# A change to a kernel

A Trainium2 kernel in raw Bass. Each change is traced through the code before it is run; then its result is given, and at the end why.

## The inputs

From the reference program:

~~~python
D_MODEL = 1024
BATCH = 1
SEQ = 1024
DEPTH = 2
DEC_BATCH = 8
DEC_SEQ = 8
PAST_LEN = 8192
PAGE_SIZE = 128
N_EVEN = (DEPTH + 1) // 2
N_ODD = DEPTH // 2
HEAD_DIM = 64
SB_HEADS = 8
SB_WIDTH = SB_HEADS * HEAD_DIM
SB_BLOCK = 128
SSM_WIDTH = D_MODEL // 2
SSM_GROUP = 16
SSM_GROUPS = SSM_WIDTH // SSM_GROUP
SSM_STATE = 64
DIL_PATTERNS = ((128, 1), (512, 4), (2048, 16))
DIL_HEADS = 4
DIL_WIDTH = DIL_HEADS * HEAD_DIM
DIL_BLOCK = 128
ML_HEADS = 4
ML_HEAD_DIM = 128
ML_WIDTH = ML_HEADS * ML_HEAD_DIM
ML_CHUNK = 64
D_FF = 4 * D_MODEL
ROPE_THETA = 10000.0
LN_EPS = 1e-5
DN_ALPHA = (2 * DEPTH) ** 0.25
DN_BETA = (8 * DEPTH) ** -0.25
EVEN_IN = 3 * SB_WIDTH + SSM_WIDTH
EVEN_OUT = SB_WIDTH + SSM_WIDTH
ODD_IN = 3 * len(DIL_PATTERNS) * DIL_WIDTH + 4 * ML_WIDTH + 2 * ML_HEADS
ODD_OUT = DIL_WIDTH + ML_WIDTH
kernel_name = "hybrid_sb_s5_dilated_mlstm_step"
~~~

The reference program's inputs, by name, type and shape:

~~~text
x_prompt: float32 [1, 1024, 1024]
x_sample: float32 [8, 8, 1024]
cache_sb_kv: float32 [1, 640, 128, 2, 8, 64]
state_ssm: float32 [1, 8, 2, 32, 64]
cache_dil0_kv: float32 [1, 8, 128, 2, 4, 64]
cache_dil1_kv: float32 [1, 8, 512, 2, 4, 64]
cache_dil2_kv: float32 [1, 8, 2048, 2, 4, 64]
state_mlstm_c: float32 [1, 8, 4, 128, 128]
state_mlstm_n: float32 [1, 8, 4, 128]
state_mlstm_m: float32 [1, 8, 4]
page_table: int32 [8, 64]
w_in_even: float32 [1, 1024, 2048]
w_out_even: float32 [1, 1024, 1024]
sb_bias: float32 [1, 8]
ssm_lambda_re: float32 [1, 32, 64]
ssm_lambda_im: float32 [1, 32, 64]
ssm_log_dt: float32 [1, 32]
ssm_b_re: float32 [1, 32, 64, 16]
ssm_b_im: float32 [1, 32, 64, 16]
ssm_c_re: float32 [1, 32, 16, 64]
ssm_c_im: float32 [1, 32, 16, 64]
ssm_d: float32 [1, 32, 16]
ssm_w_glu: float32 [1, 512, 512]
w_in_odd: float32 [1, 1024, 4360]
w_out_odd: float32 [1, 768, 1024]
mlstm_b_if: float32 [1, 2, 4]
ln_mix_g: float32 [2, 1024]
ln_mix_b: float32 [2, 1024]
ln_ffn_g: float32 [2, 1024]
ln_ffn_b: float32 [2, 1024]
ffn_w1: float32 [2, 1024, 4096]
ffn_w2: float32 [2, 4096, 1024]
~~~

## The kernel

This version passes the check below. Parts that the changes do not touch are left out, as marked.

~~~python
from contextlib import ExitStack
import numpy as np
import concourse.bass as bass
import concourse.mybir as mybir
F32 = mybir.dt.float32
I32 = mybir.dt.int32
F32R = mybir.dt.float32r
ALU = mybir.AluOpType
ACT = mybir.ActivationFunctionType
AX = mybir.AxisListType
P = 128
SEQ = 1024
DB, DS = 8, 8
NSMP = DB * DS
NT = SEQ + NSMP
# ... lines 16 to 31 left out
class Kernel:
    def __init__(self, nc, io, ctx):
        self.nc, self.io, self.ctx = nc, io, ctx
# ... lines 35 to 42 left out
    def new_xT(self, name, ctx):
        self.xT_at = next_left(self.nc)
        self.xT = ctx.enter_context(self.nc.sbuf_tensor(name, [P, KD, NT], F32))
    def high_xT(self, name):
        return self.nc.alloc_sbuf_tensor_at(name, [P, KD, NT], F32R, offset=self.xT_at)
    def sem(self, name):
        self.sems.append(self.nc.alloc_semaphore(name))
        return self.sems[-1]
    def late_sem(self, name, value):
        sem = self.nc.alloc_semaphore(name)
        self.late.append((sem, value))
        return sem
    def next_stage(self):
        self.nc.clear_and_free_semaphores(self.sems)
        self.sems = []
        self.nc.all_engine_barrier()
class HighWeights:
    def __init__(self, raw_at, first, second):
        self.raw_at, self.pieces = raw_at, (first, second)
    def part(self, k):
# ... lines 63 to 65 left out
    def __init__(self, K, name, shape, source, side="right", at=None):
        self.K, self.source, self.ctx = K, source, ExitStack()
# ... lines 68 to 79 left out
def load_exp_and_ln(nc):
    nc.scalar.add_instruction(mybir.InstLoadActFuncSet(name=nc.get_next_instruction_name(), act_func_set_id=EXP_AND_LN,
                                                       engine=mybir.EngineType.Activation, ins=[], outs=[]))
class Chain:
    def __init__(self, eng, sem, base=0):
        self.eng, self.sem, self.n, self.base = eng, sem, 0, base
    def __call__(self, ins):
        self.n += 1
        ins.then_inc(self.sem, 1)
        self.eng.wait_ge(self.sem, self.base + self.n)
# ... lines 90 to 93 left out
def turn_and_project(K, T, xH, xL, qT_at, uT_at, I, space):
    nc, io = K.nc, K.io
    w_in = io["w_in_even"][0].rearrange("(k p) n -> p k n", p=P)
    RING, PIECES, NB = 4, 4, 6
    PK = KD // PIECES
    with ExitStack() as ctx:
        sb = lambda name, shape, dt=F32: ctx.enter_context(nc.sbuf_tensor("pe_" + name, shape, dt))
        at = lambda name, offset, dt: nc.alloc_sbuf_tensor_at("pe_" + name, [P, KD, HALF], dt, offset=offset)
# ... lines 102 to 178 left out
        with nc.Block() as block:
            @block.sync
            def _(sp):
# ... lines 182 to 189 left out
                def store(t, kind):
                    r = rows_of(t)
                    rows = (io["sb_kv_prompt"][0, 0, t * P:(t + 1) * P] if t < TT - 1
# ... lines 193 to 294 left out
        self.K = K
# ... lines 296 to 307 left out
        io = self.K.io
        sp.dma_start(self.table[:, :], io["page_table"].rearrange("b n -> (b n)").rearrange("(a n) -> a n", a=1)).then_inc(self.table_loaded, 16)
        for c, b, at, src in row_blocks():
# ... lines 311 to 315 left out
        for c, b, at, src in row_blocks():
# ... lines 317 to 342 left out
def stick_both(K, T, I, factors):
    nc, io = K.nc, K.io
    blocks = prompt_blocks()
    NB, NU, CH = len(blocks), 2 * len(blocks), PIECE * P
    with ExitStack() as ctx:
        sb = lambda name, shape, dt=F32: ctx.enter_context(nc.sbuf_tensor("ss_" + name, shape, dt))
        more = sb("kv", [P, LOOSE, 4, 2 * HW])
        I.kv = [K.x[:, 0:4, :], K.x[:, 4:8, :]] + [more[:, i] for i in range(LOOSE)]
# ... lines 351 to 360 left out
        pair = om[:, 0, :]
# ... lines 362 to 371 left out
        S = {n: K.sem("ss_" + n) for n in (
            "set", "qbd", "zn", "dve", "wn", "wnt", "wntc", "pvn", "newacc", "k_turned", "logits",
            "share", "kept", "summed", "weights", "w_turned", "wT_ready", "pv_done", "om", "sel", "out", "znc", "nkept", "nsh")}
# ... lines 375 to 793 left out
class SpaceInputs:
    def __init__(self, K, ctx):
        self.K = K
# ... lines 797 to 799 left out
        self.loaded = K.nc.alloc_semaphore("s5i_ld")
    LOADS = 7
    def load(self, sp):
        io, ld = self.K.io, self.loaded
        flat = lambda n: io[n][0].rearrange("g p -> (g p)").rearrange("(j p) -> p j", p=P)
        with self.K.nc.allow_non_contiguous_dma(reason="small"):
# ... lines 806 to 815 left out
        self.K, self.I = K, I
# ... lines 817 to 829 left out
        io = self.K.io
        with self.K.nc.allow_non_contiguous_dma(reason="small"):
# ... lines 832 to 873 left out
        a.activation(m8, lrdt, ACT.Exp, scale=float(LC)).then_inc(self.mag_set, 1)
# ... lines 875 to 974 left out
def state_space(K, T, I, F):
    nc, io = K.nc, K.io
    uT = T["uT"]
    K.sems.extend([I.loaded, F.c_loaded, F.h0_loaded])
    with ExitStack() as ctx:
# ... lines 980 to 998 left out
        W = LC * SJ * SC
# ... lines 1000 to 1002 left out
        G = [g.rearrange("p (r n) -> p r n", r=2) for g in (work[:, 0, 0:2 * QUARTER * NCH],
                                                            cpad[:, :, :, :].rearrange("p r j c -> p (r j c)"))]
# ... lines 1005 to 1007 left out
        S = {n: K.sem("s5_" + n) for n in ("padz", "kz", "caz", "own",
                                           "cturn", "cS", "hturn", "h0", "wturn", "bT", "kd", "KT", "xd", "xc", "cat", "ca",
                                           "tapped", "rin", "pin", "scan", "pback", "Hset", "Hn", "yd", "yc", "lastr", "fin", "fturn", "osem", "sto")}
# ... lines 1011 to 1253 left out
    nc, io = K.nc, K.io
# ... lines 1255 to 1316 left out
def project_and_norm(K, tag, weights, kt, residual, gain, bias, high_part, low, ahead, given=None, high_w=None):
    nc, io = K.nc, K.io
# ... lines 1319 to 1332 left out
        centred, scaled, normed, turned, high, split = (K.sem(f"{tag}_{n}") for n in ("cen", "scl", "nrm", "trn", "high", "low"))
# ... lines 1334 to 1517 left out
def feed_forward(K, tag, layer, xH, xL, first_w1, gain, bias, rows, behind=None):
    nc, io = K.nc, K.io
# ... lines 1520 to 1890 left out
WINDOWS = ((128, 1), (512, 4), (2048, 16))
DILH = 4
# ... lines 1893 to 1900 left out
    r, at = t * P // (SEQ // step), t * P % (SEQ // step)
    return slice(at * step + r, (at + P - 1) * step + r + 1, step)
class FirstGroup:
    def __init__(self, K, G, weights, ahead):
        self.K, self.G, self.weights, self.ahead = K, G, weights, ahead
# ... lines 1906 to 1920 left out
        K, G, nc = self.K, self.G, self.K.nc
        at = lambda name, shape, offset, dt=F32: nc.alloc_sbuf_tensor_at("dp_" + name, shape, dt, offset=offset)
# ... lines 1923 to 1946 left out
        G = self.G
        self.ahead.start(sp)
        for t, (part, dst) in self.stores.items():
# ... lines 1950 to 1990 left out
    def low_pieces(self, v, ks):
        for k in ks:
            v.wait_ge(self.w_high, k + 1)
            v.tensor_tensor(self.wl[:, k, :], self.w[:, k, :], self.wh[:, k, :].bitcast(F32), ALU.subtract).then_inc(self.w_split, 1)
# ... lines 1995 to 1997 left out
    def low_values(self, v):
        v.wait_ge(self.v_high, 1)
        v.tensor_tensor(self.wvl[:, :, :], self.wv[:, :, :], self.wvh[:, :, :].bitcast(F32), ALU.subtract).then_inc(self.v_split, 1)
    def low_tile(self, v, t):
        r = rows_of(t)
        v.wait_ge(self.x_high, t + 1)
        v.tensor_tensor(self.xl[t % 2][:, :, 0:r], self.given(t), self.xh[t % 2][:, :, 0:r].bitcast(F32), ALU.subtract).then_inc(self.x_split, 1)
# ... lines 2005 to 2047 left out
        G = self.G
# ... lines 2049 to 2058 left out
def dilated_both(K, G, g, weights, ahead):
    nc, io = K.nc, K.io
# ... lines 2061 to 2066 left out
    before = [tile_tokens(g - 1, t).start >= tile_step(g - 1) for t in range(NTL)]
    with ExitStack() as ctx:
# ... lines 2069 to 2087 left out
        ld, qk_done, v_done, products, rotated, v_copied, turned, copied, v_stored, q_kept = (
            K.sem(tag + n) for n in ("ld", "qk", "v", "ab", "rot", "vc", "trn", "cp", "vs", "qkp"))
        mask_ld, logits, z_ready, m_ready, exps, probs, lse_ready, w_turned, pT_ready, out_done, o_copied, l_turned, l_copied, dv, lg = (
            K.sem(tag + n) for n in ("mld", "lgt", "z", "m", "e", "p", "lse", "t", "pT", "o", "oc", "lt", "lc", "dv", "lg"))
# ... lines 2092 to 2109 left out
        with nc.Block() as block:
            @block.sync
            def _(sp):
                sp.dma_start(wv[:, :, :], w_in[:, :, 2 * DW:3 * DW]).then_inc(v_loaded, 16)
                sp.dma_start(rope[:, :, :, :], io["c_rope"][g]).then_inc(ld, 16)
# ... lines 2115 to 2117 left out
                for t in range(TT):
                    for part, dst in stores(t):
                        sp.wait_ge(rotated, t + 1)
                        sp.dma_start(dst[:, 0, :], qk[part, t % 2, DW:2 * DW]).then_inc(k_stored[t % 2], 16)
                        sp.wait_ge(v_copied, t + 1)
                        sp.dma_start(dst[:, 1, :], vd[part, t, :] if t < TT - 1 else vds[:, :]).then_inc(v_stored, 16)
# ... lines 2124 to 2208 left out
            def _(v):
# ... lines 2210 to 2220 left out
                def centre(u):
# ... lines 2222 to 2231 left out
                    v.sem_inc(m_ready, 1)
# ... lines 2233 to 2244 left out
                def low_tile(t):
                    r = rows_of(t)
                    v.wait_ge(x_high, t + 1)
                    v.tensor_tensor(xl[t % 2][:, :, 0:r], given(t), xh[t % 2][:, :, 0:r].bitcast(F32), ALU.subtract).then_inc(x_split, 1)
                low_tile(0)
                for k in range(KD):
                    v.wait_ge(w_high, k + 1)
                    v.tensor_tensor(wl[:, k, :], w[:, k, :], wh[:, k, :].bitcast(F32), ALU.subtract).then_inc(w_split, 1)
                for k in range(KD):
                    v.wait_ge(v_high, k + 1)
                    v.tensor_tensor(wvl[:, k, :], wv[:, k, :], wvh[k].bitcast(F32), ALU.subtract).then_inc(v_split, 1)
                v.wait_ge(mask_ld, 16)
                v.wait_ge(ld, 16)
# ... lines 2258 to 2284 left out
            def _(a):
# ... lines 2286 to 2300 left out
                def logarithm(u):
                    a.wait_ge(probs, u + 1)
                    a.activation(l[:, u % 2, :], l[:, u % 2, :], ACT.Ln).then_inc(lg, 1)
# ... lines 2304 to 2348 left out
        mm = pe.matmul(bank[:, 0:nn], w[:, k, at:at + P], xT[:, k, n0:n0 + nn], start=(k == 0), stop=(k == KD - 1))
    return mm
DECAYED = 3 + 1 + 3 + 1 + 2 + 3
def last_prompt_and_rows(K, G, weights, next_weights, first_keys):
    nc, io = K.nc, K.io
# ... lines 2354 to 2360 left out
    with ExitStack() as ctx:
# ... lines 2362 to 2365 left out
        m, sums, rl, lse = (sb(n, [P, ZN, DILH]) for n in ("m", "sums", "rl", "lse"))
# ... lines 2367 to 2369 left out
        mask_ld, logits, z_ready, m_ready, exps, probs, lse_ready, w_turned, pT_ready, out_done, o_copied, l_turned, l_copied, own, lg = (
            K.sem(tag + n) for n in ("mld", "lgt", "z", "m", "e", "p", "lse", "t", "pT", "o", "oc", "lt", "lc", "dv", "lg"))
        at = [K.x_at]
# ... lines 2373 to 2378 left out
        gs, before, end_m, ends, one, m_out, wo = (row(n, [MH, NSMP]) for n in ("gs", "bf", "em", "ends", "one", "mo", "wo"))
        R = row("R", [P, NT])
        ld, pe_s, dv, ac, st, zeroed = (K.sem("mr_" + n) for n in ("ld", "pe", "dv", "ac", "st", "zero"))
# ... lines 2382 to 2387 left out
        with nc.Block() as block:
            @block.sync
            def _(sp):
                sp.dma_start(mask[:, :], io["c_bandmask"][1]).then_inc(mask_ld, 16)
                sp.wait_ge(zeroed, 1)
                for a in range(2):
                    col = MC0 + 3 * MW + a * MH
                    sp.dma_start(wif[:, :, 32 * a:32 * a + MH], w_in[:, :, col:col + MH]).then_inc(ld, 16)
                with nc.allow_non_contiguous_dma(reason="a few elements"):
                    sp.dma_start(bif[:, :], io["mlstm_b_if"][0].rearrange("a h -> h a"), allow_slow_non_contiguous=True).then_inc(ld, 16)
                    sp.dma_start(before[:, NCK:NE], io["state_mlstm_m"][0].rearrange("b h -> h b"), allow_slow_non_contiguous=True).then_inc(ld, 16)
                    sp.dma_start(reset[:, :], io["c_reset"]).then_inc(ld, 16)
                    sp.dma_start(selh[:, :, :], io["c_selh"]).then_inc(ld, 16)
# ... lines 2401 to 2403 left out
                    sp.dma_start(io["mlstm_m_prompt"][0].rearrange("b h -> h b"), m_out[:, NCK - 1:NCK], allow_slow_non_contiguous=True).then_inc(ld, 16)
                    sp.dma_start(io["mlstm_m_sample"][0].rearrange("b h -> h b"), m_out[:, NCK:NE], allow_slow_non_contiguous=True).then_inc(ld, 16)
                    sp.dma_start(G["Mrow_kept"], Mrow[:, 0:SEQ]).then_inc(ld, 16)
                sp.wait_ge(ld, 16 * 9)
            @block.tensor
            def _(pe):
# ... lines 2410 to 2441 left out
                def gates():
                    pe.wait_ge(ld, 96)
# ... lines 2444 to 2448 left out
                def keys(j):
                    if j == 0:
                        pe.wait_ge(weights.ready, 16)
                    if j == 2:
                        pe.wait_ge(dv, dv_at["decayed"])
                    if j >= 1:
                        pe.wait_ge(keys_kept, j if j < 2 else j - 1)
                    keys_of_third(pe, key_bank(j), weights.w, P * (j // 3), K.xT, j % 3).then_inc(keys_done, 1)
# ... lines 2457 to 2481 left out
            def _(v):
                mine, step = Chain(v, own), Chain(v, dv)
                def centre(u):
# ... lines 2485 to 2494 left out
                    v.sem_inc(m_ready, 1)
# ... lines 2496 to 2506 left out
                def forget():
                    v.wait_ge(ld, 96)
# ... lines 2509 to 2528 left out
                def ends_of_chunks():
# ... lines 2530 to 2533 left out
                    v.sem_inc(st, 1)
# ... lines 2535 to 2568 left out
            def _(a):
# ... lines 2570 to 2576 left out
                def softplus():
                    a.wait_ge(dv, dv_at["capped"])
                    a.activation(l[:, :], l[:, :], ACT.Exp).then_inc(ac, 1)
                    a.wait_ge(ac, 1)
                    a.activation(l[:, :], l[:, :], ACT.Ln, bias=one[:, 0:1]).then_inc(ac, 1)
                def row_exponents():
                    a.wait_ge(dv, dv_at["rows"])
                    a.activation(R[0:MH, :], g_[:, :], ACT.Copy).then_inc(ac, 1)
                    a.activation(R[32:32 + MH, :], x[:, :], ACT.Exp).then_inc(ac, 1)
                    a.activation(R[64:64 + MH, :], l[:, :], ACT.Exp, scale=-1.0).then_inc(ac, 1)
                    a.activation(R[96:96 + MH, :], d0[:, :], ACT.Exp).then_inc(ac, 1)
                    a.activation(wo[:, 0:NE], wo[:, 0:NE], ACT.Exp).then_inc(ac, 1)
# ... lines 2589 to 2592 left out
                for t in range(NTL + 3):
# ... lines 2594 to 2604 left out
                    if 1 <= t <= NTL:
                        a.wait_ge(probs, t)
                        a.activation(sums[:, (t - 1) % ZN, :], sums[:, (t - 1) % ZN, :], ACT.Ln).then_inc(lg, 1)
# ... lines 2608 to 2622 left out
def dilated_combine(K, tag, oT, lse, cT, slices, beside=None):
    nc, io = K.nc, K.io
    ntok = cT.shape[2]
    with ExitStack() as ctx:
# ... lines 2627 to 2630 left out
        ld, dv, e_, wr, br, us, centred, summed, logs, normed = (
            K.sem(tag + n) for n in ("ld", "dv", "e", "wr", "br", "us", "cen", "sum", "log", "nrm"))
# ... lines 2633 to 2638 left out
        with nc.Block() as block:
# ... lines 2640 to 2644 left out
            def _(sp):
                if beside:
                    w_next.start(sp)
                for g in range(3):
                    sp.dma_start(sel[32 * g:32 * g + DILH, :, :], io["c_selpair"]).then_inc(ld, 16)
            @block.vector
            def _(v):
                step = Chain(v, dv)
                def centre(s):
# ... lines 2654 to 2656 left out
                    for g in range(3):
                        v.tensor_tensor(lse[g][:, n], lse[g][:, n], mx[:, n], ALU.subtract).then_inc(centred, 1)
# ... lines 2659 to 2663 left out
                def normalise(s):
                    n = tokens(s)
                    v.wait_ge(logs, s + 1)
                    for g in range(3):
                        v.tensor_tensor(lse[g][:, n], lse[g][:, n], mx[:, n], ALU.subtract).then_inc(normed, 1)
# ... lines 2669 to 2674 left out
                for i, (pair, n0, nn) in enumerate(units):
                    v.wait_ge(br, i + 1)
# ... lines 2677 to 2682 left out
                    v.sem_inc(us, 1)
            @block.scalar
            def _(a):
# ... lines 2686 to 2690 left out
                for s in range(NS):
                    for g in range(3):
                        a.wait_ge(centred, 3 * s + g + 1)
                        a.activation(ex[g][:, tokens(s)], lse[g][:, tokens(s)], ACT.Exp).then_inc(e_, 1)
                if beside:
                    keep_keys(0)
                for s in range(NS):
                    a.wait_ge(summed, s + 1)
                    a.activation(mx[:, tokens(s)], mx[:, tokens(s)], ACT.Ln).then_inc(logs, 1)
                if beside:
                    keep_keys(1)
                for s in range(NS):
                    for g in range(3):
                        a.wait_ge(normed, 3 * s + g + 1)
                        a.activation(w[32 * g:32 * g + DILH, tokens(s)], lse[g][:, tokens(s)], ACT.Exp).then_inc(wr, 1)
# ... lines 2706 to 2709 left out
            def _(pe):
                def keys(j):
# ... lines 2712 to 2715 left out
                    keys_of_third(pe, key_b[j % 2], w_keys.w, P * (j // 3), K.xT, j % 3).then_inc(keys_done, 1)
# ... lines 2717 to 2719 left out
                pe.wait_ge(ld, 48)
                for i, (pair, n0, nn) in enumerate(units):
                    if i >= 2:
                        pe.wait_ge(us, i - 1)
                    for g in range(3):
                        rows = slice(32 * g, 32 * g + DILH)
                        pe.wait_ge(wr, 3 * (i // 2) + g + 1)
                        mm = pe.matmul(banks[3 * (i % 2) + g][:, 0:nn], sel[rows, pair, :], w[rows, n0:n0 + nn], start=True, stop=True)
                    mm.then_inc(br, 1)
# ... lines 2729 to 2736 left out
def mlstm_project(K, G, first_slab):
    nc, io = K.nc, K.io
# ... lines 2739 to 2764 left out
    rows = [io[f"cache_dil{g}_kv"][0].rearrange("b (n r) s h d -> b n r s (h d)", r=WINDOWS[g][1]) for g in groups]
# ... lines 2766 to 2769 left out
    with ExitStack() as ctx:
# ... lines 2771 to 2783 left out
        pn, on = sb("pn", [NSMP, DILH, NSMP]), sb("on", [P, 2, NSMP])
# ... lines 2785 to 2801 left out
        q_out, mask_ld, mult, red, pv = (K.sem("mp_" + n) for n in ("qo", "mk", "mu", "red", "pv"))
        k_ld, q_ld = ([K.sem(f"mp_{n}{i}") for i in range(SETS)] for n in ("kl", "ql"))
        v_ld = [K.sem(f"mp_vl{i}") for i in range(2)]
        raw, centred, exps, scaled, logs, lse_set, turned, l_turned, probs, lse_out, new_out, new_kept, fin, dv = (
            K.sem("mp_" + n) for n in ("raw", "cen", "exp", "scl", "log", "lse", "trn", "ltr", "prb", "lo", "no", "nk", "fin", "dv"))
# ... lines 2807 to 2815 left out
        with nc.Block() as block:
            @block.sync
            def _(sp):
                def keys(n):
# ... lines 2820 to 2823 left out
                    sp.dma_start(kc[n % SETS][:, 0:c * DW].rearrange("p (c e) -> p c e", c=c), rows[g][b, :, 0:c, 0, :]).then_inc(k_ld[n % SETS], 16)
# ... lines 2825 to 2860 left out
            def _(pe):
# ... lines 2862 to 2926 left out
                def collect(g):
# ... lines 2928 to 2933 left out
                    for half in range(2):
                        for pair in range(2):
                            mm = pe.matmul(oT_b[:, pair, QUAD * half:QUAD * (half + 1)], om[:, half, pair * P:(pair + 1) * P], gather[:, :],
# ... lines 2937 to 2952 left out
            def _(a):
                load_exp_and_ln(nc)
                def copy(i):
# ... lines 2956 to 2962 left out
                    elif kind == "v":
                        a.activation(ve[0:r, f, 2 * half:2 * half + 2, 0:MD], b[0:r, 0:MSLAB].rearrange("p (h d) -> p h d", h=2),
                                     ACT.Copy).then_inc(copied, 1)
                    elif kind == "kn":
# ... lines 2967 to 2972 left out
                def exponents(g):
                    a.wait_ge(centred, g + 1)
                    for h in range(DILH):
                        ins = a.activation(z[:, h, :], z[:, h, :], ACT.Exp, accum_out=l[:, h:h + 1])
                    ins.then_inc(exps, 1)
                    a.wait_ge(scaled, g + 1)
                    a.activation(l[:, :], l[:, :], ACT.Ln).then_inc(logs, 1)
# ... lines 2980 to 2996 left out
                def keep_sums(g):
                    a.wait_ge(l_turned, g + 1)
                    a.activation(G["lseTs"][g][:, :], l_b, ACT.Copy).then_inc(lse_out, 1)
# ... lines 3000 to 3004 left out
                def load_near():
                    a.dma_start(vc[:, 1, :].rearrange("p (b e) -> p b e", b=DB), rows[0][:, :, 0, 1, :].rearrange("b n e -> n b e")).then_inc(v_ld[1], 16)
                def load_pair(pair):
                    c = per_class[1]
                    for i in range(2):
                        dst = vc[:, pair % 2, i * c * DW:(i + 1) * c * DW].rearrange("p (c e) -> p c e", c=c)
                        a.dma_start(dst, rows[1][2 * pair + i, :, 0:c, 1, :]).then_inc(v_ld[pair % 2], 16)
                def load_far(b):
                    a.dma_start(vc[:, b % 2, :].rearrange("p (c e) -> p c e", c=DS), rows[2][b, :, 0:DS, 1, :]).then_inc(v_ld[b % 2], 16)
                def load_behind(n):
# ... lines 3015 to 3017 left out
                    elif n in (5, 6):
                        load_pair(n - 3)
                    elif n in (7, 8):
# ... lines 3021 to 3044 left out
            def _(v):
                step = Chain(v, dv)
# ... lines 3047 to 3054 left out
                def centre(g):
# ... lines 3056 to 3064 left out
                    v.tensor_tensor(z[:, :, :], z[:, :, :], wide(m[:, :], NK), ALU.subtract).then_inc(centred, 1)
# ... lines 3066 to 3082 left out
                def finish(g):
                    v.wait_ge(gathered, g + 1)
                    v.wait_ge(new_kept, g + 1)
                    v.tensor_tensor(G["oTs"][g][:, :, :], on[:, :, :], oT_b, ALU.add).then_inc(fin, 1)
# ... lines 3087 to 3103 left out
def mlstm_states(K, G, ahead):
    nc, io = K.nc, K.io
# ... lines 3106 to 3108 left out
    W, L, RING = MD + 1, TT - 1, 4
# ... lines 3110 to 3115 left out
    with ExitStack() as ctx:
# ... lines 3117 to 3123 left out
        rows = lambda name, shape: ctx.enter_context(nc.sbuf_tensor("ms_" + name, shape, F32))
        sCT = rows("CT", [P, 2, DB, W])
        craw = nc.alloc_sbuf_tensor_at("ms_craw", [P, 2, DB, P], F32, offset=K.xT_at + 4 * 6 * NT)
        scs = nc.alloc_sbuf_tensor_at("ms_cs", [P, 2, DB, P], F32, offset=G["rows_at"])
        nraw, nT, nTo = rows("nraw", [DB * MH, P]), rows("nT", [P, DB, MH]), rows("nTo", [P, DB, MH])
# ... lines 3129 to 3134 stand in the diff
        su_b = [bank(f"ms_u{i}", [P, 3, W]) for i in range(2)]
        ss_b = sn_b[0:NSMP, 0:2 * NSMP].rearrange("p (a k) -> p a k", a=2)
        sv_b = sn_b[0:NSMP, 2 * NSMP:2 * NSMP + 2 * W].rearrange("p (a k) -> p a k", a=2)
        sh_b = sn_b[:, 2 * NSMP + 2 * W:3 * NSMP + 2 * W]
        nTo_b = sn_b[0:DB * MH, 2 * NSMP:2 * NSMP + P]
        ld, sc, ex, er, pr, nd, hr, ht, hc, kwr, ud, cu, dv, fin, c_done, c0 = (
            K.sem("mc_" + n) for n in ("ld", "sc", "ex", "er", "pr", "nd", "hr", "ht", "hc", "kw", "ud", "cu", "dv", "fin", "cd", "c0"))
        sto = K.late_sem("mc_sto", 48)
        n_scaled, masked, dil_kept, m_ld = K.sem("mc_nsc"), K.sem("mc_masked"), K.sem("mc_dk"), [K.sem(f"mc_m{c}") for c in range(RING)]
        s_ld, tin, cin, s_sc, ms_, s_ex, s_pr, s_nd, ur, s_hr, s_ht, s_hc, pre, to, co, s_sto, nin, kr, pd = (
            K.sem("ms_" + n) for n in ("ld", "tin", "cin", "sc", "ms", "ex", "pr", "nd", "ur", "hr", "ht", "hc", "pre",
# ... lines 3146 to 3151 stand in the diff
                def running(c):
                    if c >= RING:
                        sp.wait_ge(ex, MH * (c - RING + 1))
# ... lines 3155 to 3158 left out
                    sp.dma_start(craw[:, h % 2], io["state_mlstm_c"][0, :, h].rearrange("b v k -> v b k")).then_inc(cl[h % 2], 16)
                def keep(h):
                    sp.wait_ge(co, 2 * (h + 1))
# ... lines 3162 to 3167 stand in the diff
                sp.dma_start(bmask[:, :], io["c_bmask"]).then_inc(s_ld, 16)
                running(1)
                state(0)
# ... lines 3171 to 3173 left out
                sp.wait_ge(dil_kept, 1)
# ... lines 3175 to 3190 left out
            def _(pe):
                def scores(u):
                    c, h = units[u]
                    t = slice(c * P, (c + 1) * P)
# ... lines 3195 to 3197 left out
                def values(u):
                    c, h = units[u]
                    t = slice(c * P, (c + 1) * P)
# ... lines 3201 to 3218 left out
                def sample_scores(h):
# ... lines 3220 to 3225 left out
                    pe.matmul(ss_b[:, 0, :], mkT[:, h, SEQ:NT], mqT[:, h, SEQ:NT], start=True, stop=True)
                    pe.matmul(ss_b[:, 1, :], selh[:, h, 0:NSMP], Mrow[:, SEQ:NT], start=True, stop=True).then_inc(s_sc, 1)
# ... lines 3228 to 3244 left out
                def new_states(h, i):
# ... lines 3246 to 3252 left out
                    for b in range(b0, b1):
                        mm = pe.matmul(su_b[i % 2][:, b - b0, :], kwm[:, b, :], ve[0:NSMP, L, h, :], start=True, stop=True)
# ... lines 3255 to 3258 left out
                def state_out(h, q):
                    if q == 1:
                        pe.wait_ge(co, 2 * h + 1)
                    else:
                        pe.wait_ge(ur, 3 * h + 3)
# ... lines 3264 to 3269 stand in the diff
                    if 1 <= s <= NU:
                        values(s - 1)
# ... lines 3272 to 3277 left out
                    for q in range(2):
                        if sample_at(s, 9 + q) is not None:
                            state_out(sample_at(s, 9 + q), q)
                        if sample_at(s, 3 + q) is not None:
# ... lines 3282 to 3288 stand in the diff
                        sample_turn(sample_at(s, 7))
                pe.wait_ge(cu, NU)
# ... lines 3291 to 3299 left out
            def _(p):
# ... lines 3301 to 3314 left out
                    p.tensor_tensor(kwm[:, :, :], kn[0:NSMP, L, h * MD:(h + 1) * MD].unsqueeze(1).to_broadcast([NSMP, DB, P]),
                                    wsm[:, :].unsqueeze(2).to_broadcast([NSMP, DB, P]), ALU.mult).then_inc(kr, 1)
# ... lines 3317 to 3323 stand in the diff
                for u in range(2, NU):
# ... lines 3325 to 3330 stand in the diff
                        place_keys(sample_at(u, 4))
                p.wait_ge(dil_kept, 1)
                p.wait_ge(masked, NCK)
# ... lines 3334 to 3339 stand in the diff
                    v.wait_ge(sc, u + 1)
                    if u >= 2:
                        v.wait_ge(nd, u - 1)
# ... lines 3343 to 3384 left out
                def add_states(h, i):
                    b0, b1 = GROUPS[i]
                    v.wait_ge(pd, 3 * h + i + 1)
                    v.tensor_tensor(sCT[:, h % 2, b0:b1, :], sCT[:, h % 2, b0:b1, :], su_b[i % 2][:, 0:b1 - b0, :], ALU.add).then_inc(ur, 1)
# ... lines 3389 to 3391 left out
                for s in range(STEPS):
# ... lines 3393 to 3400 left out
                    if sample_at(s, 1) is not None:
                        sample_exponents(sample_at(s, 1))
                    if sample_at(s, 3) is not None:
# ... lines 3404 to 3409 stand in the diff
                v.wait_ge(nk, MH)
                v.sem_inc(nTd, 1)
                v.wait_ge(c_done, 2)
# ... lines 3413 to 3415 left out
            def _(a):
# ... lines 3417 to 3424 left out
                def sample_exponents(h):
                    a.wait_ge(ms_, h + 1)
                    a.activation(se[:, :], se[:, :], ACT.Exp, bias=cols[0:NSMP, L, 0, h:h + 1], scale=-1.0).then_inc(s_ex, 1)
                def keep_sample(h):
                    a.wait_ge(s_ht, h + 1)
                    a.activation(K.xT[:, 2 + h, SEQ:NT], sh_b[:, 0:NSMP], ACT.Copy).then_inc(s_hc, 1)
                def state_out(h, q):
# ... lines 3432 to 3438 stand in the diff
                        a.wait_ge(masked, c + 1)
                        if s >= 2:
                            a.wait_ge(pr, s - 1)
                        a.activation(e[:, s % 2, :], Mall[:, c % RING, h, :], ACT.Exp, bias=cols[:, c, 0, h:h + 1], scale=-1.0).then_inc(ex, 1)
# ... lines 3443 to 3458 left out
                    if 1 <= s <= NU:
                        u = s - 1
                        c, h = units[u]
                        a.wait_ge(nd, u + 1)
# ... lines 3463 to 3468 stand in the diff
                        a.wait_ge(ht, u + 1)
                        a.activation(K.xT[:, 2 + h, c * P:(c + 1) * P], h_b[:, :], ACT.Copy).then_inc(hc, 1)
                a.wait_ge(nin, 2)
                a.activation(sns[:, :], nTo_b, ACT.Copy).then_inc(s_sto, 1)
def program(nc, io):
    with ExitStack() as ctx:
        K = Kernel(nc, io, ctx)
        with ExitStack() as even:
            uT = even.enter_context(nc.sbuf_tensor("uT", [P, 4, NT], F32, side="right"))
# ... lines 3478 to 3481 left out
            with ExitStack() as attn:
                T = {"uT": uT}
                T["kT"] = attn.enter_context(nc.sbuf_tensor("kT", [P, 4, NT], F32, side="right"))
                T["v"] = attn.enter_context(nc.sbuf_tensor("v_sb", [P, TT, 512], F32, side="right"))
                with ExitStack() as split:
                    T["qT"] = split.enter_context(nc.sbuf_tensor("qT", [P, 4, NT], F32, side="right"))
# ... lines 3488 to 3496 left out
                K.next_stage()
# ... lines 3498 to 3505 left out
            high, low = K.high_xT("xH0"), ffn.enter_context(nc.sbuf_tensor("xL0", [P, KD, NT], F32R))
            w1 = first_w1(K, 0)
            with nc.sbuf_tensor("po0_wh1", [P, 4, D], F32R) as second:
# ... lines 3509 to 3513 left out
        G = {"dead_at": dead_at, "top_at": top, "qs_at": top - 3 * 4 * DW}
        for i, (name, shape) in enumerate((("qs", [NSMP, DW]), ("qks", [P, 4, NSMP]), ("vds", [NSMP, DW]))):
            G[name] = [nc.alloc_sbuf_tensor_at(f"{name}{g}", shape, F32, offset=top - (3 * i + g + 1) * 4 * DW) for g in range(3)]
        kept_bytes, group_bytes = 4 * (NT + TT * 4 * MH + MH * NE), 4 * KD * 2 * DW
# ... lines 3518 to 3530 left out
        K.next_stage()
        odd = ctx.enter_context(ExitStack())
        each = lambda name, shape: [odd.enter_context(nc.sbuf_tensor(f"{name}{g}", shape, F32, side="right")) for g in range(3)]
        odd.enter_context(nc.sbuf_tensor("sample_rows", [P, 9 * DW], F32, side="right"))
        G["oTs"], G["lseTs"] = each("oTs", [P, 2, NSMP]), each("lseTs", [DILH, NSMP])
        G["loose_at"] = [G["qs_at"], G["qs_at"] - 3 * 4 * DW] + [nc._sbuf_addr_for_side("right") + i * 4 * DW for i in range(2)]
        kept, kept_at = ctx.enter_context(ExitStack()), next_left(nc)
        G["Mrow"], G["cols"], G["wold"] = (kept.enter_context(nc.sbuf_tensor(n, shape, F32)) for n, shape in (
            ("Mrow", [MH, NT]), ("cols", [P, TT, 4, MH]), ("wold", [P, MH, NE])))
        G["Mrow_kept"] = nc.dram_tensor("Mrow_kept", (MH, SEQ), F32, kind="Internal").ap()
        with ExitStack() as dil:
# ... lines 3542 to 3556 left out
            K.next_stage()
            dilated_both(K, G, 2, weights[2], None)
            K.next_stage()
# ... lines 3560 to 3563 left out
            G["cT"] = odd.enter_context(nc.sbuf_tensor("cT", [P, 2, NT], F32, side="right"))
# ... lines 3565 to 3568 left out
            first_keys = sb("mk01", [P, 2, NT])
            G["mqT"] = nc.alloc_sbuf_tensor_at("mqT", [P, MH, NT], F32, offset=K.x_at)
            G["mkT"] = nc.alloc_sbuf_tensor_at("mkT", [P, MH, NT], F32, offset=K.x_at + 4 * MH * NT)
            last_prompt_and_rows(K, G, weights, third_keys, first_keys)
            K.next_stage()
            last_keys = Ahead(K, "mp_w0k", [P, KD, MSLAB], w_keys[:, :, MSLAB:2 * MSLAB], at=w_at)
            dilated_combine(K, "dc_", G["oT"], G["lseT"], G["cT"][:, :, 0:SEQ], [(0, 512), (512, 512)],
                            (G["mkT"], first_keys, third_keys, last_keys))
            third_keys.close()
        with ExitStack() as ml:
# ... lines 3579 to 3581 left out
            G["kn"] = sb("kn", [P, TT, MW])
            G["og_at"] = next_left(nc)
            G["og"] = sb("og", [P, TT, MW])
# ... lines 3585 to 3592 stand in the diff
            mlstm_states(K, G, weights)
        kept.close()
        K.next_stage()
        high, low = K.high_xT("xH1"), layer.enter_context(nc.sbuf_tensor("xL1", [P, KD, NT], F32R))
# ... lines 3597 to 3606 left out
class FirstChunk(Ahead):
# ... lines 3608 to 3622 left out
    def set_low(self, v):
        v.wait_ge(self.high_set, 1)
        v.tensor_tensor(self.low[:, :, :].rearrange("p k n -> p (k n)"), self.w[:, :],
                        self.high[:, :, :].rearrange("p k n -> p (k n)").bitcast(F32), ALU.subtract).then_inc(self.low_set, 1)
def first_w1(K, layer):
    return FirstChunk(K, layer)
def group_weights(K, g, at=None):
# ... lines 3630 to 3647 left out
def constants():
# ... lines 3649 to 3661 left out
    for g, (_, dil) in enumerate(WINDOWS):
# ... lines 3663 to 3665 left out
        pos[:SEQ], pos[SEQ:NT] = order, PAST + np.arange(NSMP) % DS
# ... lines 3667 to 3679 left out
    reset = np.ones((MH, NT), np.float32)
# ... lines 3681 to 3689 left out
    c["c_selpair"] = (heads[:, None, None] == (2 * np.arange(2)[:, None] + np.arange(P)[None, :] // HD)[None]).astype(np.float32)
# ... lines 3691 to 3697 left out
    arrays, io = {}, {}
# ... lines 3699 to 3701 left out
        io[name] = nc.dram_tensor(f"in_{name}", a.shape, _mybir.dt.from_np(a.dtype), kind="ExternalInput").ap()
    for name, a in constants().items():
        arrays[name] = a
        io[name] = nc.dram_tensor(name, a.shape, _mybir.dt.from_np(a.dtype), kind="ExternalInput").ap()
    for name, shape in _OUTS:
        io[name] = nc.dram_tensor(f"out_{name}", shape, _mybir.dt.float32, kind="ExternalOutput").ap()
# ... lines 3708 to 3710 left out
~~~

## The check

Each version is built for the chip and then run in the instruction-level simulator with its race detector on. The run must end, and the outputs must be finite and agree with the reference within bounds. A version can fail by a data race, a semaphore race, a deadlock, NaN or inf, wrong values, a read of memory that it has not written, or a refusal by the build. The simulator fills memory that was never written with NaN and refuses most reads of bytes that still belong to an earlier tile.

## Change 1, to the kernel above

~~~diff
--- before.py
+++ after.py
@@ -3129,6 +3129,11 @@
         selh, smask, bmask = rows("selh", [MH, MH, P]), rows("mask", [NSMP, NSMP]), rows("bmask", [NSMP, DB])
         qm, kwm, wsm = rows("qm", [P, DB, NSMP]), rows("kwm", [NSMP, DB, P]), rows("wsm", [NSMP, DB])
         se, spT, shg, snm, sden = rows("e", [NSMP, NSMP]), rows("pT", [NSMP, NSMP]), rows("hg", [NSMP, P]), rows("nm", [NSMP, W]), rows("den", [NSMP, 2])
+        oTs, lseTs, cTs = G["oTs"], G["lseTs"], G["cT"][:, :, SEQ:NT]
+        dmx, dsel, dt_ = rows("dmx", [DILH, NSMP]), rows("dsel", [P, 2, P]), rows("dt", [P, NSMP])
+        dex, dw = [rows(f"de{g}", [DILH, NSMP]) for g in range(3)], rows("dw", [P, NSMP])
+        d_ld, d_dv, d_cen, d_e, d_sum, d_log, d_nrm, d_wr, d_br, d_us = (
+            K.sem("dd_" + n) for n in ("ld", "dv", "cen", "e", "sum", "log", "nrm", "wr", "br", "us"))
         bank = lambda name, shape: ctx.enter_context(nc.psum_tensor(name, shape, F32))
         s_b, n_b, u_b, h_b = bank("mc_s", [P, MH, P]), bank("mc_n", [P, 2, W]), bank("mc_u", [P, W]), bank("mc_h", [P, P])
         t_b, sn_b = bank("ms_t", [P, 4, P]), bank("ms_sn", [P, 512])
@@ -3146,6 +3151,8 @@
                                        "to", "co", "sto", "nin", "kr", "pd"))
         qz, wsr, nTr, nk, nTd = (K.sem("ms_" + n) for n in ("qz", "wsr", "nTr", "nk", "nTd"))
         cl, st = [K.sem("ms_cl0"), K.sem("ms_cl1")], [K.late_sem(f"ms_st{i}", 32) for i in range(2)]
+        spread = su_b[0][:, :, :].rearrange("p a b -> p (a b)")
+        share_at = lambda pair, g: spread[:, (3 * pair + g) * NSMP:(3 * pair + g + 1) * NSMP]
         with nc.Block() as block:
             @block.sync
             def _(sp):
@@ -3162,6 +3169,8 @@
                     sp.dma_start(io["mlstm_c_sample"][0, :, h].rearrange("b v k -> v b k"), scs[:, h % 2]).then_inc(st[h % 2], 16)
                 sp.dma_start(mask[:, :], io["c_mlmask"]).then_inc(ld, 16)
                 running(0)
+                for g in range(3):
+                    sp.dma_start(dsel[32 * g:32 * g + DILH, :, :], io["c_selpair"]).then_inc(d_ld, 16)
                 sp.dma_start(nraw[:, :], io["state_mlstm_n"][0].rearrange("b h k -> (b h) k")).then_inc(s_ld, 16)
                 sp.dma_start(selh[:, :, :], io["c_selh"]).then_inc(s_ld, 16)
                 sp.dma_start(smask[:, :], io["c_mlmask_s"]).then_inc(s_ld, 16)
@@ -3264,6 +3273,14 @@
                     for b in range(4):
                         mm = pe.transpose(t_b[:, b, :], sCT[:, h % 2, 4 * q + b, 0:MD], K.ident[:, :])
                     mm.then_inc(to, 1)
+                def spread_shares():
+                    pe.wait_ge(d_ld, 48)
+                    pe.wait_ge(d_wr, 3)
+                    for pair in range(2):
+                        for g in range(3):
+                            part = slice(32 * g, 32 * g + DILH)
+                            mm = pe.matmul(share_at(pair, g), dsel[part, pair, :], dw[part, :], start=True, stop=True)
+                    mm.then_inc(d_br, 1)
                 for s in range(STEPS):
                     if s < NU:
                         scores(s)
@@ -3282,7 +3299,11 @@
                             state_in(sample_at(s, 3 + q), q)
                     if sample_at(s, 5) is not None:
                         sample_values(sample_at(s, 5))
+                    if s == 4:
+                        spread_shares()
                     if sample_at(s, 6) is not None:
+                        if s == 6:
+                            pe.wait_ge(d_us, 2)
                         new_states(sample_at(s, 6), 0)
                         new_states(sample_at(s, 6), 1)
                     if sample_at(s, 7) is not None:
@@ -3317,7 +3338,6 @@
                 p.memset(qm[:, :, :].rearrange("p a b -> p (a b)"), 0.0).then_inc(qz, 1)
                 p.wait_ge(ld, 16)
                 add_mask(0)
-                p.tensor_copy(K.xT[:, 0:2, :], G["cT"][:, :, :]).then_inc(dil_kept, 1)
                 add_mask(1)
                 p.wait_ge(qz, 1)
                 p.wait_ge(s_ld, 64)
@@ -3325,6 +3345,9 @@
                     c, h = units[u]
                     if h == 1 and 2 <= c + 1 < NCK:
                         add_mask(c + 1)
+                    if u == 6:
+                        p.wait_ge(d_us, 2)
+                        p.tensor_copy(K.xT[:, 0:2, :], G["cT"][:, :, :]).then_inc(dil_kept, 1)
                     if sample_at(u, 2) is not None:
                         place_queries(sample_at(u, 2))
                     if sample_at(u, 4) is not None:
@@ -3334,6 +3357,28 @@
             @block.vector
             def _(v):
                 step = Chain(v, dv)
+                dstep = Chain(v, d_dv)
+                def dilated_maximum():
+                    dstep(v.tensor_tensor(dmx[:, :], lseTs[0][:, :], lseTs[1][:, :], ALU.max))
+                    dstep(v.tensor_tensor(dmx[:, :], dmx[:, :], lseTs[2][:, :], ALU.max))
+                    for g in range(3):
+                        v.tensor_tensor(lseTs[g][:, :], lseTs[g][:, :], dmx[:, :], ALU.subtract).then_inc(d_cen, 1)
+                def dilated_sum():
+                    v.wait_ge(d_e, 3)
+                    dstep(v.tensor_tensor(dmx[:, :], dex[0][:, :], dex[1][:, :], ALU.add))
+                    v.tensor_tensor(dmx[:, :], dmx[:, :], dex[2][:, :], ALU.add).then_inc(d_sum, 1)
+                def dilated_shares():
+                    v.wait_ge(d_log, 1)
+                    for g in range(3):
+                        v.tensor_tensor(lseTs[g][:, :], lseTs[g][:, :], dmx[:, :], ALU.subtract).then_inc(d_nrm, 1)
+                def dilated_outputs(pair):
+                    v.wait_ge(d_br, 1)
+                    c = cTs[:, pair, :]
+                    dstep(v.tensor_tensor(c, oTs[0][:, pair, :], share_at(pair, 0), ALU.mult))
+                    for g in (1, 2):
+                        dstep(v.tensor_tensor(dt_[:, :], oTs[g][:, pair, :], share_at(pair, g), ALU.mult))
+                        dstep(v.tensor_tensor(c, c, dt_[:, :], ALU.add))
+                    v.sem_inc(d_us, 1)
                 v.memset(CT[:, :, :].rearrange("p a b -> p (a b)"), 0.0).then_inc(c0, 1)
                 def weights(u):
                     v.wait_ge(ex, u + 1)
@@ -3404,6 +3449,15 @@
                         sample_weights(sample_at(s, 3))
                     if sample_at(s, 6) is not None:
                         sample_outputs(sample_at(s, 6))
+                    if s == 0:
+                        dilated_maximum()
+                    elif s == 2:
+                        dilated_sum()
+                    elif s == 3:
+                        dilated_shares()
+                    elif s == 5:
+                        dilated_outputs(0)
+                        dilated_outputs(1)
                     if sample_at(s, 7) is not None:
                         decay(sample_at(s, 7))
                         add_states(sample_at(s, 7), 0)
@@ -3432,7 +3486,10 @@
                     if h >= 2 and q == 0:
                         a.wait_ge(st[h % 2], 16 * (h // 2))
                     a.wait_ge(to, 2 * h + q + 1)
+                    if h == 0 and q == 0:
+                        a.wait_ge(d_us, 2)
                     a.activation(scs[:, h % 2, 4 * q:4 * q + 4, :], t_b[:, :, :], ACT.Copy).then_inc(co, 1)
+                load_exp_and_ln(nc)
                 for s in range(STEPS):
                     if s < NU:
                         c, h = units[s]
@@ -3463,6 +3520,17 @@
                         if u >= 2:
                             a.wait_ge(hr, u - 1)
                         a.activation(nm[:, u % 2, :], n_b[:, 1, :], ACT.Copy, scale=cols[:, c, 1, h:h + 1]).then_inc(n_scaled, 1)
+                    if s == 1:
+                        for g in range(3):
+                            a.wait_ge(d_cen, g + 1)
+                            a.activation(dex[g][:, :], lseTs[g][:, :], ACT.Exp).then_inc(d_e, 1)
+                    elif s == 2:
+                        a.wait_ge(d_sum, 1)
+                        a.activation(dmx[:, :], dmx[:, :], ACT.Ln).then_inc(d_log, 1)
+                    elif s == 3:
+                        for g in range(3):
+                            a.wait_ge(d_nrm, g + 1)
+                            a.activation(dw[32 * g:32 * g + DILH, :], lseTs[g][:, :], ACT.Exp).then_inc(d_wr, 1)
                     if 3 <= s < NU + 3:
                         u = s - 3
                         c, h = units[u]
@@ -3585,8 +3653,6 @@
             mlstm_project(K, G, last_keys)
             last_keys.close()
             weights.close()
-            K.next_stage()
-            dilated_combine(K, "dd_", G["oTs"], G["lseTs"], G["cT"][:, :, SEQ:NT], [(0, NSMP)])
             po1_at = (right - 4 * 6 * D) // 32 * 32
             weights = Ahead(K, "po1_w", [P, 6, D], io["w_out_odd"][0].rearrange("(k p) n -> p k n", p=P), at=po1_at)
             G["rows_at"] = right
~~~

### Trace

1. The hunks in order.
 - Hunk 1: new SBUF rows `dmx`, `dsel`, `dt`, `de0..2`, `dw`, and ten semaphores `dd_*`.
 - Hunk 2: `spread`, a flat view of PSUM `su_b[0]`, and `share_at`.
 - Hunk 3: SP loads `dsel` three times on `d_ld`.
 - Hunk 4: PE gains `spread_shares`.
 - Hunk 5: PE calls it at `s == 4`, and waits `d_us` at `s == 6`.
 - Hunks 6 and 7: the Pool copy `cT` to `K.xT[:, 0:2]` moves from before `add_mask(1)` to `u == 6`, behind `d_us`.
 - Hunks 8 and 9: vector helpers, called at s = 0, 2, 3 and 5.
 - Hunk 10: ACT waits `d_us` before its first `scs` write, and loads the exp/ln table.
 - Hunk 11: ACT does Exp at s = 1, Ln at s = 2 and Exp at s = 3.
 - Hunk 12: one `next_stage` and the separate `dilated_combine(K, "dd_", ...)` go.

2. Sizes. `dmx` 256 bytes, `dsel` 1024, `dt` 256, three `de` 768, `dw` 256: 2560 bytes a partition. The total of the stage cannot be formed, since much of the allocation is left out. `su_b[0]` is [P, 3, 129], or 387 floats. The last share is pair 1, g 2: columns 320 to 384. It fits, in one 2 KiB bank.

3. Are operands initialised? `dsel` is written only on rows 32g to 32g+4, and the matmul reads `dsel[part, pair, :]` on just those rows, after `pe.wait_ge(d_ld, 48)`; three DMAs give 48, the full count. `dw` is written by ACT on the same rows, and PE waits `d_wr` 3. `lseTs` and `oTs` were written in `mlstm_project` by `keep_sums` and `finish`. `dex`, `dmx` and `dt_` are written before each read.

4. The vector and ACT chain.
 - s = 0: `dmx` = max of two, `dstep` waits 1; max with the third, waits 2; three subtracts bring `d_cen` to 3.
 - s = 1: ACT waits 1, 2, 3 and brings `d_e` to 3.
 - s = 2: vector waits `d_e` 3, so the old reads of `dmx` by the subtracts are over as well. It writes `dmx`, waits `d_dv` 3, adds, and `d_sum` is 1. ACT waits it, takes Ln in place, and `d_log` is 1.
 - s = 3: vector waits `d_log`, subtracts in place (ACT's reads of `lseTs` ended at `d_e` 3), and `d_nrm` reaches 3. ACT waits each, writes `dw`, and `d_wr` reaches 3.
 - s = 4: PE does six matmuls and `d_br` is 1.
 - s = 5: vector does five chained steps per pair, so `d_dv` ends at 13, and `sem_inc(d_us)` follows the wait on the last step each time. `d_us` reaches 2.
 No wait has a second incrementer. The missing increment on the first five matmuls is harmless: the Trainium skill states that MATMULs complete in program order.

5. Operand rules. Each product has one PSUM input, `share_at`, and one SBUF input; the page on PSUM permits at most one. SBUF pairs of `tensor_tensor` start at partition 0. The shifted write to `dw[32 * g...]` starts on a quadrant boundary. Pool's copy touches SBUF alone.

6. Six matmuls from row groups 0, 32 and 64 write one bank. Is that a bank conflict? The removed path gave each g its own bank, `banks[3 * (i % 2) + g]`. The Trainium skill's PSUM page says that two TensorE writes from different row tiles into one bank and quadrant collide when they overlap. These have K = 4 at starts 0, 32 and 64, M = 128 and N = 64, back to back with no wait between them. That is a genuine hazard on the chip. The columns are disjoint and each has `start=True`, so nothing accumulates; the simulated numbers come out right if PE writes run in order. Whether the detector compares two PE row tiles cannot be read from the code. This stays open as a possible B.

7. Does `su_b[0]` collide with `new_states`? At s = 6 PE runs `pe.wait_ge(d_us, 2)` before `new_states(..., 0)`, so vector has finished its reads. That is right if the first sample has `sample_at(6, 6)` = 0. The definition is left out; state_out at offset 9 and place_keys at offset 4 are consistent with it.

8. Cycles between engines. ACT at s = 2 waits `d_sum` after its printed `n_scaled` work, and vector at s = 2 needs `d_e` from s = 1 and `ex` from the head of ACT's step 2. ACT at s = 3 waits `d_nrm` of vector's step 3, whose `weights(3)` needs `ex` 4, issued at ACT's head. PE at s = 4 waits `d_wr` from ACT's step 3, which needs `nd` 3 from PE's step 3. Vector at s = 5 needs `d_br` of step 4. Every edge points backwards or to an earlier part of the same step.

9. Pool's wait for `d_us` at u = 6 needs masks only for c = 0 and 1 (units 0 to 7, if four heads per chunk). `add_mask(2)` comes at u = 5 and needs `running(2)`. SP waits `dil_kept` after `running(1)`, `state(0)` and three lines left out. If `running(2)` stood behind that wait, Pool at u = 5 and SP would block each other. With `RING` = 4, the first four `running` calls need no `ex` wait, so three lines have room for `running(2)`, `running(3)` and another load. The deciding lines are left out; a deadlock is not shown.

10. Moving the copy removes an implied order. Before, `dil_kept` preceded `place_keys`, `kr`, `pd`, `ur`, `to` and so ACT's `scs` write. Now `place_keys` for h = 0 is at u = 4, ahead of the copy at u = 6. ACT's new wait covers vector's use of `oTs`, `lseTs` and `cT`, but not Pool's read of `cT`. Is `cT` under `scs`? `scs` is 8192 bytes at `G["rows_at"]` = `right`, and `right` is defined in lines left out. The name suggests `sample_rows` with the small `oTs` and `lseTs` beside it; then `cT`, allocated later, lies below `right`, under `po1_w`, and SP's wait on `dil_kept` would guard that load. In that reading `d_us` is the exact guard. If `right` is instead the start of `cT`, this is a race. The printed lines favour the first without settling it.

11. Lost stage boundary. In the old code `dilated_combine` was followed by `mlstm_states` with no `next_stage` printed in `program` between them, so the block's end or an unseen line inside separated them. The same boundary now follows `mlstm_project`. Its semaphores may live on beside about 66 of this stage, which with some 35 from `mlstm_project` stays below the 256 on the core, of which some are reserved. Names differ (`mp_`, `mc_`, `ms_`, `dd_`).

12. Activation tables. `load_exp_and_ln` precedes the loop, and Exp, Ln and Copy are all that the printed lines use. A redundant load changes no value.

13. Weighing. The semaphore arithmetic and the data flow close. Open are the shared bank from three row groups, the overlay of `scs` on `cT`, and SP's wait; none is shown to fail by the printed lines. The riskiest new access is `new_states` reusing `su_b[0]`, closed by `pe.wait_ge(d_us, 2)`. The forecast is a pass, with a race as the chief alternative.

Verdict before the run: it passes the check (chance of passing: 63 in 100).

### Result

The version failed with a data race.

~~~text
PsumBankConflict: PSUM bank conflict (core 0): PE WRITE(ms_u0) and the earlier PE WRITE(ms_u0) both use PSUM bank 6, partitions 0-31, and nothing orders them: the earlier instruction is PE instruction #15680 and engine PE is only synchronized with PE instructions through #15670. PSUM collision: two Tensor Engine matmuls from different row tiles (stationary operands at SBUF partitions 0 and 32, tiling mode 32x128) write the same PSUM bank quadrant (partitions 0-127 and 0-127) without ordering. The PE array runs different row tiles of one tiling mode concurrently; on trn2 this is NRT error 1004 (PSUM_COLLISION) at 4 or more fp32 columns per matmul and silently wrong sums at 1-2 columns.
Prior Instruction I-33633 :  PE Matmult wait:S[dd_wr]>=3 out=[dt.float32@ms_u0_set:[[387, 128], [1, 64]]] in=[dt.float32@ms_dw_set:[[64, 4], [1, 64]], dt.float32@ms_dsel_set:[[256, 4], [1, 128]]] start_tensor_calc=True stop_tensor_calc=True tile_size=(32, 128) tile_position=(0, 0) 
Current Instruction I-33634 :  PE Matmult out=[dt.float32@ms_u0_set+64:[[387, 128], [1, 64]]] in=[dt.float32@ms_dw_set+2048:[[64, 4], [1, 64]], dt.float32@ms_dsel_set+8192:[[256, 4], [1, 128]]] start_tensor_calc=True stop_tensor_calc=True tile_size=(32, 128) tile_position=(32, 0) 
~~~

## Trying a fix

Step 6 found this: I-33633 (`tile_position=(0, 0)`) and I-33634 (`(32, 0)`) are g 0 and g 1 of pair 0, both in `ms_u0`, bank 6. All row groups need completion waits between them; with `g` outermost, two suffice, and no further bank is needed.

~~~diff
--- before.py
+++ after.py
@@ -3277,9 +3277,11 @@
                     pe.wait_ge(d_ld, 48)
                     pe.wait_ge(d_wr, 3)
-                    for pair in range(2):
-                        for g in range(3):
-                            part = slice(32 * g, 32 * g + DILH)
+                    for g in range(3):
+                        part = slice(32 * g, 32 * g + DILH)
+                        if g > 0:
+                            pe.wait_ge(d_br, g)
+                        for pair in range(2):
                             mm = pe.matmul(share_at(pair, g), dsel[part, pair, :], dw[part, :], start=True, stop=True)
-                    mm.then_inc(d_br, 1)
+                        mm.then_inc(d_br, 1)
                 for s in range(STEPS):
                     if s < NU:
@@ -3373,5 +3375,5 @@
                         v.tensor_tensor(lseTs[g][:, :], lseTs[g][:, :], dmx[:, :], ALU.subtract).then_inc(d_nrm, 1)
                 def dilated_outputs(pair):
-                    v.wait_ge(d_br, 1)
+                    v.wait_ge(d_br, 3)
                     c = cTs[:, pair, :]
                     dstep(v.tensor_tensor(c, oTs[0][:, pair, :], share_at(pair, 0), ALU.mult))
~~~

Each change of row group now waits for the completion of the previous group's last matmul, and the two matmuls inside a group share a row tile. Vector waits for all three increments, so it reads no share early. PE waits only on its own issued work, so no cycle is added, and no space is taken. What remains is a fault hidden behind this one: the Pool copy of `cT` against `scs`, or SP's wait on `dil_kept`. A pass is more likely. Chance of passing: 80 in 100.

The patched version passed the check.

The run confirms that waits between row groups clear the conflict and that no second fault stops the check; the patched version was not run on a chip. The patch cures the fault: `pe.wait_ge(d_br, g)` orders the groups, and the vector wait for 3 covers all six products. It gives up overlap between the three row groups. The two hunks were tested only together.

## Why change 1 failed

The rule that decides the case is on the PSUM page and in the message: two TensorE writes from different row tiles of one tiling mode must not go to one bank and quadrant with nothing ordering them. It goes by bank and quadrant, so disjoint columns are no excuse. Before the change, `banks[3 * (i % 2) + g]` gave each of the six products its own entry of `banks`; the allocation of `banks` is left out.

The hazard is real on the chip: the skill page measured error 1004 for such writes at four or more fp32 columns. This kernel on a chip: not run.

The trace in hindsight. Step 6 described the hazard and then left it "as a possible B", saying that whether the detector compares row tiles "cannot be read from the code". The check names its race detector, and the PSUM page states the rule. The printed lines already gave the row starts, the one bank and the missing wait. That was enough to forecast a failure.

Step 4 called the missing increment on the first five matmuls harmless because MATMULs complete in program order. That supports a single `d_br` increment as a completion signal but does not license different row tiles in one bank. Step 13 then ranked `new_states` as the riskiest access, above the hazard of step 6, and said that none of the open points is shown to fail by the printed lines. For the shared bank that is false.

The worries of steps 9 and 10 concern lines that the repair leaves alone; the patched version passed with them.

To carry over. When matmuls of one tiling mode with operands at different 32-partition starts write PSUM, check each pair for a shared bank and quadrant with no wait or explicit drain between; disjoint columns and program order on TensorE do not excuse different row tiles of one mode.
